# Layer-0 pre-norm fed from a host-transposed input, with retimed output weights, head rescaling and post-norm tail

A Trainium2 kernel in Tile, reviewed for correctness before it was run.

## The reference

~~~python
import math
import jax, jax.numpy as jnp
from jax import lax
import numpy as np
D_MODEL = 1024
BATCH = 1
SEQ = 2048
DEPTH = 2
DEC_BATCH = 1
DEC_SEQ = 512
PAST_LEN = 128
MIX_WIDTH = D_MODEL
POOL_WIDTH = MIX_WIDTH // 2
ATTN_WIDTH = MIX_WIDTH - POOL_WIDTH
POOL_WINDOWS = (2, 4, 8, 16)
N_POOL_GROUPS = len(POOL_WINDOWS)
POOL_GROUP_DIM = POOL_WIDTH // N_POOL_GROUPS
DIFF_HEAD_DIM = 64
N_HEADS = ATTN_WIDTH // (2 * DIFF_HEAD_DIM)
V_HEAD_DIM = 2 * DIFF_HEAD_DIM
ROPE_THETA = 10000.0
Q_BLOCK = 128
NORM_EPS = 1e-6
SUBLN_EPS = 1e-5
IN_WIDTH = 2 * POOL_WIDTH + 4 * ATTN_WIDTH
SPLIT_POINTS = (POOL_WIDTH, 2 * POOL_WIDTH, 2 * POOL_WIDTH + ATTN_WIDTH,
                2 * POOL_WIDTH + 2 * ATTN_WIDTH, 2 * POOL_WIDTH + 3 * ATTN_WIDTH)
kernel_name = "hybrid_pool_diffattn_encoder"
def rms_norm(x, g, eps=NORM_EPS):
    xf = x.astype(jnp.float32)
    y = xf * lax.rsqrt(jnp.mean(xf * xf, axis=-1, keepdims=True) + eps)
    return (y * g.astype(jnp.float32)).astype(x.dtype)
def rope(x, S):
    dh = x.shape[-1]
    pos = jnp.arange(S, dtype=jnp.float32)
    inv_freq = ROPE_THETA ** (-jnp.arange(0, dh, 2, dtype=jnp.float32) / dh)
    ang = pos[:, None] * inv_freq[None, :]
    cos = jnp.concatenate([jnp.cos(ang), jnp.cos(ang)], -1)[None, :, None, None, :].astype(x.dtype)
    sin = jnp.concatenate([jnp.sin(ang), jnp.sin(ang)], -1)[None, :, None, None, :].astype(x.dtype)
    x1, x2 = jnp.split(x, 2, axis=-1)
    return x * cos + jnp.concatenate([-x2, x1], axis=-1) * sin
def multiscale_pool(u, pool_w, pool_scale):
    B, S, _ = u.shape
    uf = u.astype(jnp.float32).reshape(B, S, N_POOL_GROUPS, POOL_GROUP_DIM)
    cs = jnp.concatenate([jnp.zeros((B, 1, N_POOL_GROUPS, POOL_GROUP_DIM), jnp.float32),
                          jnp.cumsum(uf, axis=1)], axis=1)
    t = jnp.arange(S)
    means = []
    for g, w in enumerate(POOL_WINDOWS):
        lo = jnp.clip(t - w // 2, 0, S)
        hi = jnp.clip(t - w // 2 + w, 0, S)
        csg = cs[:, :, g]
        s = jnp.take(csg, hi, axis=1) - jnp.take(csg, lo, axis=1)
        means.append(s / (hi - lo).astype(jnp.float32)[None, :, None])
    diff = (jnp.stack(means, axis=2) - uf).astype(u.dtype)
    out = jnp.einsum('bsgc,gcd->bsgd', diff, pool_w).reshape(B, S, POOL_WIDTH)
    return out * pool_scale
def diff_attention(q, k, v, lam, subln_g, lambda_init):
    B, S, H, _, dh = q.shape
    nblk = S // Q_BLOCK
    qb = q.reshape(B, nblk, Q_BLOCK, H, 2, dh).transpose(1, 0, 2, 3, 4, 5)
    scale = dh ** -0.5
    def block(qblk):
        s = jnp.einsum('bqhcd,bkhcd->bhcqk', qblk, k,
                       preferred_element_type=jnp.float32) * scale
        p = jax.nn.softmax(s, axis=-1)
        a = p[:, :, 0] - lam * p[:, :, 1]
        return jnp.einsum('bhqk,bkhe->bqhe', a.astype(v.dtype), v)
    o = lax.map(block, qb)
    o = o.transpose(1, 0, 2, 3, 4).reshape(B, S, H, V_HEAD_DIM)
    o = rms_norm(o, subln_g, SUBLN_EPS) * (1.0 - lambda_init)
    return o.reshape(B, S, ATTN_WIDTH)
def layer(x, l, pre_g, w_in, pool_w, pool_scale, lq1, lk1, lq2, lk2, subln_g, w_out, post_g):
    B, S, _ = x.shape
    h = rms_norm(x, pre_g)
    proj = h @ w_in
    u, zp, q, k, v, za = jnp.split(proj, SPLIT_POINTS, axis=-1)
    pool_out = multiscale_pool(u, pool_w, pool_scale) * jax.nn.silu(zp)
    q = rope(q.reshape(B, S, N_HEADS, 2, DIFF_HEAD_DIM), S)
    k = rope(k.reshape(B, S, N_HEADS, 2, DIFF_HEAD_DIM), S)
    v = v.reshape(B, S, N_HEADS, V_HEAD_DIM)
    lambda_init = 0.8 - 0.6 * math.exp(-0.3 * l)
    lam = (jnp.exp(jnp.sum(lq1.astype(jnp.float32) * lk1.astype(jnp.float32)))
           - jnp.exp(jnp.sum(lq2.astype(jnp.float32) * lk2.astype(jnp.float32)))
           + lambda_init)
    attn_out = diff_attention(q, k, v, lam, subln_g, lambda_init) * jax.nn.silu(za)
    y = jnp.concatenate([pool_out, attn_out], axis=-1) @ w_out
    return x + rms_norm(y, post_g)
def trunk(x, pre_norm_g, w_in, pool_w, pool_scale, lambda_q1, lambda_k1,
          lambda_q2, lambda_k2, subln_g, w_out, post_norm_g):
    for l in range(DEPTH):
        x = layer(x, l, pre_norm_g[l], w_in[l], pool_w[l], pool_scale[l],
                  lambda_q1[l], lambda_k1[l], lambda_q2[l], lambda_k2[l],
                  subln_g[l], w_out[l], post_norm_g[l])
    return x
def setup_inputs(seed: int = 0) -> dict:
    key = jax.random.key(seed)
    ks = jax.random.split(key, 14)
    f32 = jnp.float32
    return {
        "x_prompt": jax.random.normal(ks[0], (BATCH, SEQ, D_MODEL), f32),
        "x_sample": jax.random.normal(ks[1], (DEC_BATCH, DEC_SEQ, D_MODEL), f32),
        "pre_norm_g": 1.0 + 0.02 * jax.random.normal(ks[2], (DEPTH, D_MODEL), f32),
        "w_in": jax.random.normal(ks[3], (DEPTH, D_MODEL, IN_WIDTH), f32) * D_MODEL ** -0.5,
        "pool_w": jax.random.normal(ks[4], (DEPTH, N_POOL_GROUPS, POOL_GROUP_DIM, POOL_GROUP_DIM), f32) * POOL_GROUP_DIM ** -0.5,
        "pool_scale": 1.0 + 0.02 * jax.random.normal(ks[5], (DEPTH, POOL_WIDTH), f32),
        "lambda_q1": 0.1 * jax.random.normal(ks[6], (DEPTH, DIFF_HEAD_DIM), f32),
        "lambda_k1": 0.1 * jax.random.normal(ks[7], (DEPTH, DIFF_HEAD_DIM), f32),
        "lambda_q2": 0.1 * jax.random.normal(ks[8], (DEPTH, DIFF_HEAD_DIM), f32),
        "lambda_k2": 0.1 * jax.random.normal(ks[9], (DEPTH, DIFF_HEAD_DIM), f32),
        "subln_g": 1.0 + 0.02 * jax.random.normal(ks[10], (DEPTH, V_HEAD_DIM), f32),
        "w_out": jax.random.normal(ks[11], (DEPTH, MIX_WIDTH, D_MODEL), f32) * MIX_WIDTH ** -0.5,
        "post_norm_g": 1.0 + 0.02 * jax.random.normal(ks[12], (DEPTH, D_MODEL), f32),
    }
def reference(x_prompt, x_sample, pre_norm_g, w_in, pool_w, pool_scale, lambda_q1, lambda_k1,
              lambda_q2, lambda_k2, subln_g, w_out, post_norm_g):
    y_prompt = trunk(x_prompt, pre_norm_g, w_in, pool_w, pool_scale, lambda_q1, lambda_k1,
                     lambda_q2, lambda_k2, subln_g, w_out, post_norm_g)
    y_sample = trunk(x_sample, pre_norm_g, w_in, pool_w, pool_scale, lambda_q1, lambda_k1,
                     lambda_q2, lambda_k2, subln_g, w_out, post_norm_g)
    return (y_prompt, y_sample)
_drawn_inputs = setup_inputs
def setup_inputs(seed=0):
    import zlib
    import numpy as np
    out = dict(_drawn_inputs(seed))
    spreads = {}
    factors = {'pool_scale': 3.444, 'lambda_q2': 2.851, 'subln_g': 3.72, 'post_norm_g': 2.752}
    for name, (base, spread) in spreads.items():
        noise = np.random.default_rng([zlib.crc32(name.encode()), seed]).standard_normal(out[name].shape)
        drawn = base * np.exp(spread * noise) if base else spread * noise
        out[name] = __import__('jax').numpy.asarray(drawn.astype(out[name].dtype))
    for name, factor in factors.items():
        out[name] = (out[name] * factor).astype(out[name].dtype)
    return out
~~~

## The kernel before

This version passed the check below.

Parts that the change does not touch are left out, as marked.

~~~python
import math
from contextlib import ExitStack
import numpy as np
import concourse.bass as bass
import concourse.tile as tile
from concourse import mybir
from concourse._compat import with_exitstack
from concourse.masks import make_identity
F32 = mybir.dt.float32
F32R = mybir.dt.float32r
BF16 = mybir.dt.bfloat16
AF = mybir.ActivationFunctionType
ALU = mybir.AluOpType
AX = mybir.AxisListType
PSUM = bass.MemoryType.PSUM
DRAM = bass.MemoryType.DRAM
P = 128
D = 1024
KT = D // P
DEPTH = 2
H = 4
DH = 64
GROUPS = 4
WINDOWS = (2, 4, 8, 16)
NORM_EPS = 1e-6
SUBLN_EPS = 1e-5
TB = 512
QB = 256
HALO = 8
FILL = 6
AGAIN = 2
RAW = 6
FAST = 1
SLOW = 3
LATER = 8
ONE = 2
PREP = 12
FIRST = 14
LAST = 10
PAD = 18 * 1024
WGAP = 3
LAGS = (1, 3, 3, 1, 4)
QUICK = (0, 1, 1, 0, 0)
EARLY = ("u", "zp")
COLS = {"u": 0, "zp": 512, "q": 1024, "k": 1536, "v": 2048, "za": 2560}
KINDS = ("u", "zp", "k", "v", "q", "za")
def f32(ap):
    return ap.bitcast(F32)
@with_exitstack
def trunk_kernel(ctx: ExitStack, tc: tile.TileContext, a, outs):
    nc = tc.nc
    streams = [
        dict(n="p", S=2048, x=a["x_prompt"], y=outs[0]),
        dict(n="s", S=512, x=a["x_sample"], y=outs[1]),
    ]
    const = ctx.enter_context(tc.tile_pool(name="const", bufs=1))
    small = ctx.enter_context(tc.tile_pool(name="small", bufs=8))
    dram = ctx.enter_context(tc.tile_pool(name="dram", bufs=1, space=DRAM))
    psum = ctx.enter_context(tc.tile_pool(name="psum", bufs=1, space=PSUM))
    BANKS = {"sc": 4, "tr": 2, "ot": 1, "mm": 1}
    taken = dict.fromkeys(BANKS, 0)
    def bank(tag):
        taken[tag] += 1
        return psum.tile([P, TB], F32, name=f"{tag}{taken[tag] % BANKS[tag]}")
    def sbuf(name, bufs, side="left"):
        return tc.tile_pool(name=name, bufs=bufs, side=side, reuse_waits="tile")
    ident = const.tile([P, P], F32, name="ident")
    make_identity(nc, ident)
    ones = const.tile([P, P], F32R, name="ones")
    onef = const.tile([P, 1], F32, name="onef")
    nc.vector.memset(onef, 1.0)
    nc.vector.tensor_copy(ones, onef.to_broadcast([P, P]))
    mhalf = const.tile([P, 8], F32, name="mhalf")
    nc.vector.memset(mhalf, -0.5)
    minus = const.tile([P, 1], F32, name="minus")
    nc.vector.memset(minus, -1.0)
    efix = const.tile([P, GROUPS, 2 * HALO], F32, name="efix")
    for st in streams:
        n, S = st["n"], st["S"]
        st["rstat"] = const.tile([P, S // P, H], F32, name=f"rstat_{n}")
        st["ks"] = [dram.tile([2, 2, 32, 2, 2, S], F32, name=f"ks_{n}{i}") for i in range(2)]
        st["qs"] = [dram.tile([2, 2, 32, 2, 2, S], F32, name=f"qs_{n}{i}") for i in range(2)]
        st["vs"] = [[dram.tile([P, S // P, P], F32, name=f"vs_{n}{h}{i}") for i in range(2)] for h in range(H)]
        st["gs"] = [dram.tile([P, S], F32, name=f"gs_{n}{h}") for h in range(H)]
        st["zs"] = [dram.tile([P, S], F32, name=f"zs_{n}{g}") for g in range(GROUPS)]
        st["us"] = [dram.tile([P, S], F32, name=f"us_{n}{g}") for g in range(GROUPS)]
        st["mp"] = dram.tile([P, GROUPS, 2, S], F32, name=f"mp_{n}")
        st["mh"] = dram.tile([P, H, S], F32, name=f"mh_{n}")
        st["xs"] = dram.tile([S, D], F32, name=f"xs_{n}")
        st["ys"] = dram.tile([S, D], F32, name=f"ys_{n}")
    pr, sa = streams
    def split(hi, lo, src, hi_eng, lo_eng):
        if hi_eng is nc.scalar:
            nc.scalar.activation(hi, src, AF.Copy)
# ... lines 95 to 99 left out
    def layer_consts(l, c, p):
# ... lines 101 to 103 left out
        lt = p["t"].tile([P, 4 * P], F32, name="ra")[:, : 4 * DH].rearrange("p (i n) -> p i n", i=4)
        for i, k in enumerate(("lambda_q1", "lambda_k1", "lambda_q2", "lambda_k2")):
            nc.sync.dma_start(lt[:, i, :], a[k][l : l + 1, :].to_broadcast([P, DH]))
        prod = p["t"].tile([P, 4 * P], F32, name="rb")[:, : 2 * DH].rearrange("p (i n) -> p i n", i=2)
        nc.vector.tensor_tensor(prod, lt[:, 0::2, :], lt[:, 1::2, :], op=ALU.mult)
        dots = const.tile([P, 2], F32, name="dots")
        nc.vector.reduce_sum(dots, prod, axis=AX.X)
        ex = const.tile([P, 2], F32, name="ex")
        nc.scalar.activation(ex, dots, AF.Exp)
        nlam = const.tile([P, 1], F32, name="nlam")
        nc.vector.tensor_tensor(nlam, ex[:, 1:2], ex[:, 0:1], op=ALU.subtract)
        nc.vector.tensor_scalar(nlam, nlam, -lam_init, None, op0=ALU.add)
        c["nlam"] = nlam
        sg = const.tile([P, 1], F32, name="sg")
        nc.sync.dma_start(sg, a["subln_g"][l, :].rearrange("(p o) -> p o", o=1))
        nc.vector.tensor_scalar(sg, sg, 0.5 * (1.0 - lam_init), None, op0=ALU.mult)
        c["sg"] = sg
        psc = const.tile([P, GROUPS], F32, name="psc")
        nc.sync.dma_start(psc, a["pool_scale"][l, :].rearrange("(g p) -> p g", p=P))
        nc.vector.tensor_scalar(psc, psc, 0.5, None, op0=ALU.mult)
        c["psc"] = psc
        pwr = p["t"].tile([P, GROUPS * P], F32, name="t1").rearrange("p (g n) -> p g n", g=GROUPS)
        nc.sync.dma_start(pwr, a["pool_w"][l].rearrange("g c d -> c g d"))
        c["pwh"] = const.tile([P, GROUPS, P], F32R, name="pwh")
        c["pwl"] = const.tile([P, GROUPS, P], F32R, name="pwl")
        split(c["pwh"], c["pwl"], pwr, nc.gpsimd, nc.gpsimd)
    def norm_block(l, c, st, tb, ht, xp, hts, early, free=lambda: True, more=None, slow=0):
        src = st["x"] if l == 0 else st["xs"]
        xs, rss = [], []
        def load(t):
            x = (more if t < 3 else xp).tile([P, D], F32, name="xt")
            r0 = tb * TB + t * P
            nc.sync.dma_start(x, src[r0 : r0 + P, :])
            if st is pr and tb == t == 0:
                nc.sync.dma_start(c["gpre"], a["pre_norm_g"][l : l + 1, :].to_broadcast([P, D]))
            xs.append(x)
        def stat(t):
            junk = xp.tile([P, D], BF16, name="junk", bufs=1)
            ss = small.tile([P, 1], F32, name="ss")
            nc.scalar.activation(junk, xs[t], AF.Square, accum_out=ss)
            nc.vector.tensor_scalar(ss, ss, 1.0 / D, NORM_EPS, op0=ALU.mult, op1=ALU.add)
            rs = small.tile([P, 1], F32, name="rs")
            nc.gpsimd.tensor_tensor(rs, ss, mhalf[:, :1], op=ALU.pow)
            rss.append(rs)
        def scale(t):
            nc.vector.scalar_tensor_tensor(xs[t], xs[t], rss[t], c["gpre"], op0=ALU.mult, op1=ALU.mult)
        def turn(t, k0):
            ps = bank("tr")
            for k in range(4):
                nc.tensor.transpose(ps[:, k * P : (k + 1) * P], xs[t][:, (k0 + k) * P : (k0 + k + 1) * P], ident)
            dst = (slice(None), slice(k0, k0 + 4), slice(t * P, (t + 1) * P))
            split(hi[dst], lo[dst], ps.rearrange("p (k n) -> p k n", k=4), nc.scalar, nc.vector)
        def pause(n):
            for _ in range(n):
                yield
        def begin():
            hts[st["n"], tb] = hi, lo, cs = [
                ht().tile([P, n, TB], d, name=name) for name, n, d in (("hth", KT, F32R), ("htl", KT, F32R), ("cs", 2, F32))
            ]
            nc.sync.dma_start(cs, a["rope"][:, :, tb * TB : (tb + 1) * TB])
            return hi, lo
        if early:
            for t in range(4):
                load(t)
                yield from pause(early)
                stat(t)
                yield from pause(early + 1)
                scale(t)
                yield
            while not free():
                yield
            hi, lo = begin()
            for t in range(4):
                for k0 in (0, 4):
                    turn(t, k0)
                    yield from pause(1 + slow)
            return
        for t in range(4):
            load(t)
        yield
        hi, lo = begin()
        yield from pause(2)
        if l == tb == 0:
            steps = [(stat, 0), (scale, 0), (stat, 1), (scale, 1), (stat, 2), (turn, 0, 0), (turn, 0, 4), (scale, 2), (stat, 3)]
            steps += [(turn, 1, 0), (turn, 1, 4), (scale, 3), (turn, 2, 0), (turn, 2, 4), (turn, 3, 0), (turn, 3, 4)]
        else:
            steps = [(stat, 0), (stat, 1), (scale, 0), (stat, 2), (scale, 1), (turn, 0, 0), (turn, 0, 4), (stat, 3), (scale, 2)]
            steps += [(turn, 1, 0), (turn, 1, 4), (scale, 3), (turn, 2, 0), (turn, 2, 4), (turn, 3, 0), (turn, 3, 4)]
        for step in steps:
            step[0](*step[1:])
            if step[0] is not stat:
                yield
    def load_raw(l, job, half, p):
        raw = p["wr"].tile([P, 4, 256], F32, name="wr")
        nc.sync.dma_start(raw, a["w_in"][l, 2 * KINDS.index(job[0]) + job[1], :, 4 * half : 4 * half + 4, :])
        return raw
    def load_w(raw, p, hi_eng, lo_eng, later=None):
        wh = p["w"].tile([P, 4, 256], F32R, name="wh")
        wl = p["w"].tile([P, 4, 256], F32R, name="wl")
        if later is None:
            split(wh, wl, raw, hi_eng, lo_eng)
        else:
            later.append(lambda: split(wh, wl, raw, hi_eng, lo_eng))
        return wh, wl
    def project(st, tb, kind, pair, w, ht, p, tag, halfway):
        hh, hl, cs = ht
        sl = slice(tb * TB, (tb + 1) * TB)
        if kind == "v":
            for t2 in range(2):
                ps = bank(tag)
                for j in range(2):
                    ts = slice((2 * t2 + j) * P, (2 * t2 + j + 1) * P)
                    for k in range(KT):
                        for i, (h, m) in enumerate(((hh, 0), (hl, 0), (hh, 1))):
                            nc.tensor.matmul(ps[:, j * 256 : (j + 1) * 256], lhsT=h[:, k, ts], rhs=w[k // 4][m][:, k % 4, :], start=k + i == 0, stop=k == KT - 1 and i == 2)
# ... lines 219 to 222 left out
                def store(ps=ps, t0=tb * 4 + 2 * t2):
                    r = p["t"].tile([P, TB], F32, name="ra")
                    nc.scalar.activation(r, ps, AF.Copy)
                    yield
                    hl2 = p["t"].tile([P, 2, TB], F32R, name="hl")
# ... lines 228 to 248 left out
    def evacuate(st, sl, kind, pair, sub, ps, cs, raws, p):
        h = 2 * pair + sub
        if kind == "u":
            o = p["t"].tile([P, TB], F32, name="ra")
# ... lines 253 to 255 left out
        if kind in ("za", "zp"):
            th = p["t"].tile([P, TB], F32, name="rb")
            nc.scalar.activation(th, ps, AF.Tanh, scale=0.5)
            o = p["t"].tile([P, TB], F32, name="ra")
# ... lines 260 to 265 left out
        r = p["t"].tile([P, TB], F32, name="ra" if sub == 0 else "rb")
# ... lines 267 to 272 left out
        for x, (r1, r2, op) in enumerate(((raws[0], raws[1], ALU.subtract), (raws[1], raws[0], ALU.add))):
            t1 = p["t"].tile([P, TB], F32, name="t1")
            t2 = p["t"].tile([P, TB], F32, name="t2")
# ... lines 276 to 280 left out
            hl2 = p["t"].tile([P, 2, TB], F32R, name="hl")
# ... lines 282 to 284 left out
            yield
    def stream(l, jobs, nxt, hts, p, hook, later):
        def load(j, raw):
            if j == 1:
                return load_w(raw, p, nc.scalar, nc.vector, later)
# ... lines 290 to 304 left out
    def pool_block(c, st, tb, u_p, t_p, tag):
        S = st["S"]
        for g, w in enumerate(WINDOWS):
            u = u_p.tile([P, TB + 2 * HALO], F32, name="u", bufs=1)
# ... lines 309 to 315 left out
            z = u_p.tile([P, TB], F32, name="z", bufs=1)
            nc.sync.dma_start(z, st["zs"][g][:, tb * TB : (tb + 1) * TB])
            j0, cur, step = HALO - w // 2, u, 1
            while step < w:
                n = TB + w - 2 * step
                nx = u_p.tile([P, TB + 2 * HALO], F32, name="sum")
# ... lines 322 to 332 left out
            df = u_p.tile([P, TB], F32, name="df", bufs=1)
            nc.vector.scalar_tensor_tensor(df, cur[:, j0 : j0 + TB], 1.0 / w, u[:, HALO : HALO + TB], op0=ALU.mult, op1=ALU.subtract)
            yield
            d = u_p.tile([P, 2, TB], F32R, name="dhl", bufs=1)
# ... lines 337 to 343 left out
            mx = u_p.tile([P, TB], F32, name="df", bufs=1)
            nc.vector.scalar_tensor_tensor(mx, ps, c["psc"][:, g : g + 1], z, op0=ALU.mult, op1=ALU.mult)
            yield
            hl = t_p.tile([P, 2, TB], F32R, name="hl")
            split(hl[:, 0], hl[:, 1], mx, nc.scalar, nc.vector)
            nc.sync.dma_start(st["mp"][:, g, :, tb * TB : (tb + 1) * TB], f32(hl))
    def attention(c, p, po, fill):
        EH = 2 * TB
        def load_head(st, h):
            S = st["S"]
            n = min(S, EH)
            if n < EH:
                k = po["kv"].tile([P, 2, TB], F32R, name="k")
# ... lines 357 to 359 left out
                v = po["kv"].tile([P, 2, S // P, P], F32R, name="v")
# ... lines 361 to 366 left out
            for m in range(2):
                for c0 in range(0, S, n):
                    t = p["k"].tile([P, EH], F32R, name="ks")
# ... lines 370 to 373 left out
            for c0 in range(0, S, n):
                for i in range(2):
                    t = p["v"].tile([P, 8, P], F32R, name="v")
# ... lines 377 to 379 left out
        def load_q(st, h, qb):
            q = p["q"].tile([P, 2, 2, QB], F32R, name="q")
# ... lines 382 to 393 left out
        def peak(s, ch):
            if s["nch"] == 1:
                s["nm"] = small.tile([P, 1], F32, name="nm")
                nc.vector.tensor_reduce(s["nm"], s["ps"][ch], axis=AX.X, op=ALU.max, negate=True)
                return
            if ch == 0:
                s["mx"] = small.tile([P, 4], F32, name="mx")
            nc.vector.reduce_max(s["mx"][:, ch : ch + 1], s["ps"][ch], axis=AX.X)
            if ch == s["nch"] - 1:
                s["nm"] = small.tile([P, 1], F32, name="nm")
                nc.vector.tensor_reduce(s["nm"], s["mx"][:, : s["nch"]], axis=AX.X, op=ALU.max, negate=True)
        def expo(s, ch):
            m = s["m"]
            if ch == 0 and m == 0:
                s["b"]["z"][s["qt"]] = small.tile([P, 2, 4], F32, name="zc", bufs=16)
            if s["nch"] == 1:
                if s["qt"] == 0:
                    s["b"][f"e{m}"] = p[f"e{m}"].tile([P, EH], F32, name=f"e{m}")
                s["e"].append(s["b"][f"e{m}"][:, s["qt"] * TB : (s["qt"] + 1) * TB])
            elif ch % 2 == 0:
                s["e"].append(p[f"e{m}"].tile([P, EH], F32, name=f"e{m}"))
            dst = s["e"][ch // 2][:, ch % 2 * TB : (ch % 2 + 1) * TB]
            nc.scalar.activation(dst, s["ps"][ch], AF.Exp, bias=s["nm"], accum_out=s["b"]["z"][s["qt"]][:, m, ch : ch + 1])
        def combine(b, qt):
# ... lines 418 to 420 left out
            r1 = small.tile([P, 1], F32, name="r1")
            nco = small.tile([P, 1], F32, name="nco")
# ... lines 423 to 431 left out
        def flip(b, unit):
# ... lines 433 to 438 left out
            hi = p["at"].tile([P, 2, QB], F32R, name="ath")
            lo = p["at"].tile([P, 2, QB], F32R, name="atl")
# ... lines 441 to 455 left out
        def finish(b):
            st, h, qb, ot = b["st"], b["h"], b["qb"], b["ot"]
            qs = slice(qb * QB, (qb + 1) * QB)
            sq = p["o"].tile([P, QB], F32, name="sq")
            nc.scalar.activation(sq, ot[:, :QB], AF.Square)
            mt = p["o"].tile([P, QB], F32, name="mt")
# ... lines 462 to 465 left out
            shl = p["o"].tile([P, 2, QB], F32R, name="shl", bufs=2)
# ... lines 467 to 473 left out
        def scales(b, sq, ps):
# ... lines 475 to 478 left out
            v = small.tile([P, 2], F32, name="v")
            nc.vector.reduce_sum(v, sums, axis=AX.X)
            yield
            e2 = small.tile([P, 2], F32, name="e2")
# ... lines 483 to 488 left out
        def block(st, h, qb, ks, vs, q=None):
# ... lines 490 to 492 left out
            b["g"] = p["o"].tile([P, QB], F32, name="g", bufs=2)
            nc.sync.dma_start(b["g"], st["gs"][h][:, qb * QB : (qb + 1) * QB])
            for qt in range(2):
                for m in range(2):
                    b["sets"].append(dict(b=b, qt=qt, m=m, nch=nch, ps=[], e=[]))
            jobs = [(s, ch) for s in b["sets"] for ch in range(nch)]
            for i in range(0, len(jobs), 4):
                yield jobs[i : i + 4]
        def blocks():
            nq, ns = pr["S"] // QB, sa["S"] // QB
            ahead = None
            for h in range(H):
                kv = load_head(pr, h)
                for qb in range(nq):
                    yield from block(pr, h, qb, *kv[:2], kv[2] if qb == 0 else None)
                    if h == H - 1:
                        n = qb
                        if qb == nq - 1:
                            fill.last()
                        if qb == 0:
                            fill.all()
                            ahead = load_head(sa, 0)
                        if n % ns == 0:
                            skv = ahead
                        if qb == nq - 1:
                            fill.first(1)
                        yield from block(sa, n // ns, n % ns, *skv)
                        if n % ns == 0 and n // ns + 1 < H:
                            ahead = load_head(sa, n // ns + 1)
        units, flipped, done, closing, summing = [], [], [], [], []
        pend, later = [], []
        src = blocks()
        nxt = next(src)
        live = [0, 0]
        step, scaling, finishing, left = 0, [], [], []
        while True:
            need = [sum(s["m"] == m and ch % 2 == 0 and (s["nch"] > 1 or s["qt"] == 0) for s, ch in nxt) for m in range(2)]
            jobs = nxt if live[0] + need[0] <= 8 and live[1] + need[1] <= 3 else []
            if not (nxt or pend or later or units or flipped or finishing or scaling or summing):
                return left
            def turn():
                if units:
                    b, u = units.pop(0)
# ... lines 536 to 542 left out
            flipped.clear()
            early = late = None
            for g in scaling:
                next(g)
# ... lines 547 to 590 left out
            if early:
                values(*early)
            if not (nxt or pend):
                summing, closing = summing + closing, []
            scaling = [scales(*squares(*args)) for args in summing]
# ... lines 596 to 599 left out
            if jobs:
                live = [live[0] + need[0], live[1] + need[1]]
                nxt = next(src, [])
    terms = ((0, "h"), (1, "h"), (0, "l"))
    halves = [slice(nh * TB, (nh + 1) * TB) for nh in range(2)]
    def load_rows(l, k, pool):
        raw = pool.tile([P, D], F32, name="wor")
        nc.sync.dma_start(raw, a["w_out"][l, k * P : (k + 1) * P, :])
        return raw
    def load_wout(l, p, wo, ks, raws, pools):
        for k in ks:
            raw = raws.pop(0)
            wp = p["wop" if k < GROUPS else "woa"]
            wo["h", k] = wp.tile([P, D], F32R, name=f"woh{k}")
            wo["l", k] = wp.tile([P, D], F32R, name=f"wol{k}")
            if k < GROUPS:
                split(wo["h", k], wo["l", k], raw, nc.scalar, nc.vector)
            else:
                for ns in halves:
                    for _ in range(WGAP):
                        yield
                    split(wo["h", k][:, ns], wo["l", k][:, ns], raw[:, ns], nc.scalar, nc.gpsimd)
            if k + 2 < KT:
                raws.append(load_rows(l, k + 2, pools[k % 2]))
            if k < GROUPS:
                yield
    def pool_products(ps, wo, mix, ts, ns):
        for g in range(GROUPS):
            for i, (m, w) in enumerate(terms):
                nc.tensor.matmul(ps, lhsT=mix[:, g, m, ts], rhs=wo[w, g][:, ns], start=g + i == 0, stop=g == GROUPS - 1 and i == 2)
                if (g, i) != (GROUPS - 1, 2):
                    yield
    def load_mix(st, t0, n, pool):
        mix = pool.tile([P, GROUPS, 2, n], F32R, name="mixp")
        src = st["mp"][:, :, :, t0 : t0 + n].rearrange("p k i n -> p (k i) n")
        nc.sync.dma_start(f32(mix).rearrange("p k i n -> p (k i) n"), src)
        return mix
    def pooled_outputs(wo, p):
        todo = [(st, t) for st in streams for t in range(st["S"] // P)]
        mixes = []
        for i in range(len(todo)):
            for st, t in todo[len(mixes) : i + 2]:
                mixes.append(load_mix(st, t * P, P, p["mixp"]))
            st, t = todo[i]
            for nh, ns in enumerate(halves):
                ps = bank("mm")
                yield from pool_products(ps, wo, mixes[i], slice(0, P), ns)
                def store(ps=ps, st=st, t=t, ns=ns):
                    o = p["yo"].tile([P, TB], F32, name="yo")
                    nc.scalar.activation(o, ps, AF.Copy)
                    nc.sync.dma_start(st["ys"][t * P : (t + 1) * P, ns], o)
                    return
                    yield
                yield store()
            yield True
    def drop(q):
        if q and next(q[0], q) is q:
            q.pop(0)
    def each(q):
        q[:] = [g for g in q if next(g, q) is not q]
    def spread(ps, st, t):
        for h in range(H):
            wide = st["rstat"][:, t, h : h + 1].to_broadcast([P, P])
            nc.tensor.transpose(ps[:, h * P : (h + 1) * P], wide, ident)
    def rescale(ps, src, m, hl, lo_eng):
        nc.vector.tensor_tensor(m, ps.rearrange("p (h n) -> p h n", h=H), src, op=ALU.mult)
        split(hl[:, 0], hl[:, 1], m, nc.scalar, lo_eng)
    def head_products(ps, hl, wo, ns):
        todo = [(hl[:, m, h, :], wo[w, GROUPS + h]) for h in range(H) for m, w in terms]
        for i, (lhsT, w) in enumerate(todo):
            nc.tensor.matmul(ps, lhsT=lhsT, rhs=w[:, ns], start=i == 0, stop=i == len(todo) - 1)
            yield i
    def phase3(l, wo, scaling, pairs, early, ready, ph, mixed, kept, es, nxt):
        if not nxt:
            es.enter_context(sbuf("pad", 1)).tile([P, PAD], F32, name="pad")
        y_p = es.enter_context(sbuf("y", 6))
        d_p, m_p = ph["d"], ph["m"]
        gpost = y_p.tile([P, D], F32, name="gpost", bufs=1)
        nc.sync.dma_start(gpost, a["post_norm_g"][l : l + 1, :].to_broadcast([P, D]))
        order = [(st, t) for st in streams for t in range(st["S"] // P)]
        tiles = []
        def load(st, t):
            s = dict(st=st, t=t, hl=ready.get((st["n"], t)), y=y_p.tile([P, D], F32, name="y"))
# ... lines 683 to 685 left out
            if key not in pairs:
                pairs[key] = d_p.tile([P, H, 2 * P], F32, name="mixh")
                nc.sync.dma_start(pairs[key], st["mh"][:, :, t0 : t0 + 2 * P])
            s["h"] = pairs[key][:, :, t % 2 * P : (t % 2 + 1) * P]
            tiles.append(s)
        def scale(s):
            if s["hl"] is not None:
                return
            ps = bank("mm")
            spread(ps, s["st"], s["t"])
            yield
            s["hl"] = m_p.tile([P, 2, H, P], F32R, name="hl")
            rescale(ps, s["h"], m_p.tile([P, H, P], F32, name="mixs"), s["hl"], nc.gpsimd)
            yield
        def products(s):
            done = early.get((s["st"]["n"], s["t"]))
            for nh, ns in enumerate(halves):
                if done:
                    ps = done[nh]
                else:
                    ps = bank("sc")
                    for i in head_products(ps, s["hl"], wo, ns):
                        if i % 3 == 2:
                            yield
                nc.vector.tensor_tensor(s["y"][:, ns], ps, s["y"][:, ns], op=ALU.add)
                if fast(s):
                    posts.append(post_half(s, ns))
                    next(posts[-1])
            if not fast(s):
                posts.append(post(s["st"], s["t"], s))
        def fast(s):
            return not nxt and len(tiles) == len(order) and any(s is x for x in tiles[-FAST:])
        def post_half(s, ns):
            st, t, y = s["st"], s["t"], s["y"]
            if ns.start == 0:
                s["sy"] = small.tile([P, 2], F32, name="sy2")
            junk = y_p.tile([P, D], BF16, name="junk", bufs=1)
            nc.scalar.activation(junk[:, ns], y[:, ns], AF.Square, accum_out=s["sy"][:, ns.start // TB : ns.start // TB + 1])
            nc.vector.tensor_tensor(y[:, ns], y[:, ns], gpost[:, ns], op=ALU.mult)
            yield
            if ns.start:
                ss = small.tile([P, 1], F32, name="sy")
                nc.gpsimd.tensor_tensor(ss, s["sy"][:, 0:1], s["sy"][:, 1:2], op=ALU.add)
                nc.gpsimd.tensor_scalar(ss, ss, 1.0 / D, NORM_EPS, op0=ALU.mult, op1=ALU.add)
                rs = small.tile([P, 1], F32, name="ry")
                nc.gpsimd.tensor_tensor(rs, ss, mhalf[:, :1], op=ALU.pow)
                for ns in halves:
                    nc.vector.scalar_tensor_tensor(y[:, ns], y[:, ns], rs, s["x"][:, ns], op0=ALU.mult, op1=ALU.add)
                    nc.sync.dma_start(st["y"][t * P : (t + 1) * P, ns], y[:, ns])
        def post(st, t, s):
            def pause(n):
                for _ in range(n):
                    yield
            y = s["y"]
            lags = LAGS if nxt or len(tiles) < len(order) or s is not tiles[-2] else QUICK
            yield from pause(lags[0])
            junk = y_p.tile([P, D], BF16, name="junk", bufs=1)
            ss = small.tile([P, 1], F32, name="sy")
            nc.scalar.activation(junk, y, AF.Square, accum_out=ss)
            yield from pause(lags[1])
            nc.gpsimd.tensor_scalar(ss, ss, 1.0 / D, NORM_EPS, op0=ALU.mult, op1=ALU.add)
            rs = small.tile([P, 1], F32, name="ry")
            nc.gpsimd.tensor_tensor(rs, ss, mhalf[:, :1], op=ALU.pow)
            yield from pause(lags[2])
            nc.vector.scalar_tensor_tensor(y, y, rs, gpost, op0=ALU.mult, op1=ALU.mult)
            yield from pause(lags[3])
            nc.gpsimd.tensor_tensor(y, y, s["x"], op=ALU.add)
            yield from pause(lags[4])
            dst = st["y"] if l == DEPTH - 1 else st["xs"]
            (nc.scalar if lags is LAGS else nc.sync).dma_start(dst[t * P : (t + 1) * P, :], y)
        posts = []
        for x in order[:3]:
            load(*x)
        for g in scaling:
            next(g, None)
        scaling = []
        for s in tiles[:2]:
            for _ in scale(s):
                pass
        for n in range(len(order)):
            if n + 3 < len(order):
                load(*order[n + 3])
            s = tiles[n]
            s["x"] = y_p.tile([P, D], F32, name="xr", bufs=2)
            nc.sync.dma_start(s["x"], (s["st"]["x"] if l == 0 else s["st"]["xs"])[s["t"] * P : (s["t"] + 1) * P, :])
            if n + 2 < len(order):
                scaling.append(scale(tiles[n + 2]))
            for _ in products(tiles[n]):
                each(posts)
                drop(scaling)
                if nxt and n >= PREP:
                    nxt.prepare()
        mixed.close()
        kept.close()
# ... lines 780 to 782 left out
    ORDERED = {mybir.EngineType.PE, mybir.EngineType.Activation, mybir.EngineType.DVE, mybir.EngineType.Pool}
    class Layer:
        def __init__(self, l):
            self.l = l
            self.base, self.extra, self.first = ExitStack(), ExitStack(), ExitStack()
            self.p = open_pools(self.base, "left", x=2, hta=1)
            self.more = self.extra.enter_context(sbuf("more", 3))
            self.c = {"gpre": self.more.tile([P, D], F32, name="gpre", bufs=1)}
            w0 = self.first.enter_context(sbuf("w0", 2))
            self.hts, self.norms, self.waiting, self.unused, self.w0 = {}, [], set(), set(), []
            two = [(pr, 2), (pr, 3)]
            jobs = [(kind, pair, [(pr, 0), (pr, 1)], "sc") for kind in KINDS for pair in range(2)]
            jobs[0][2].pop()
            jobs.insert(AGAIN, (*jobs[0][:2], [(pr, 1)], "sc"))
            self.n1 = len(jobs)
            jobs += [(kind, pair, two + [(sa, 0)] if kind in EARLY else two, "sc") for kind in KINDS for pair in range(2)]
            self.n2 = len(jobs)
            jobs += [(kind, pair, [(sa, 0)], "mm") for kind in KINDS if kind not in EARLY for pair in range(2)]
            self.jobs = jobs
            self.unused.add("hta")
            self.norm(pr, 0, "hta", 2 if l else 0, SLOW)
            self.steps = self.begin(dict(w=w0, wr=w0))
        def begin(self, pw):
            def load(half):
                return load_raw(self.l, self.jobs[0], half, pw)
            def steps(n):
                for _ in range(n):
                    drop(self.norms)
                    yield
            if self.l == 0:
                drop(self.norms)
                raws = [load(0), load(1)]
                for raw in raws:
                    yield from steps(8)
# ... lines 817 to 825 left out
        def prepare(self):
            next(self.steps)
        def norm(self, st, tb, ht, early, slow=0):
            def run():
                yield from norm_block(
                    self.l, self.c, st, tb, lambda: self.p[ht], self.p["x"], self.hts, early, lambda: ht in self.unused, self.more, slow
                )
                self.waiting.discard((st["n"], tb))
            self.waiting.add((st["n"], tb))
            self.norms.append(run())
        def run(self, posts, before):
# ... lines 837 to 857 left out
            def hook(j, n):
                if (j, n) in starts:
                    starts[j, n]()
                if j < n2:
                    st, tb = jobs[j][2][n]
                    while (st["n"], tb) in self.waiting:
                        drop(norms)
            products = stream(l, jobs, self.w0, self.hts, p, hook, later)
# ... lines 866 to 914 left out
            def follow():
                if slow and ("l", GROUPS - 1) in wo:
                    drop(slow)
                if tails:
                    tails[0][1] += 1
                    if next(tails[0][0], tails) is tails:
                        tails.pop(0)
            def fill(n):
                if not raws and not po:
                    raws.append(load_rows(l, 0, pa["raw"]))
# ... lines 925 to 939 left out
            def fill_all():
                while not po:
                    empty()
                    fill(6)
                    empty()
                    while tails and not po:
                        follow()
            def output_weights():
# ... lines 948 to 950 left out
                po.update(open_pools(aux, "right", wop=1, yo=2, mixp=2))
                rows = pa["raw"], po["wor"]
                raws.append(load_rows(l, 1, po["wor"]))
                tails.append([load_wout(l, po, wo, range(GROUPS), raws, rows), 0])
                slow.append(load_wout(l, po, wo, range(GROUPS, KT), raws, rows))
                products.append(pooled_outputs(wo, po))
            products = [products]
            def mix_ahead():
                while slow:
                    drop(slow)
                t = po["wor"].tile([P, D], F32, name="wor")
                pairs["p", 0] = t.rearrange("p (h n) -> p h n", h=H)
                nc.sync.dma_start(pairs["p", 0], pr["mh"][:, :, : 2 * P])
            def first_outputs():
                def prepare(t, m, hl):
                    ps = bank("tr")
                    spread(ps, pr, t)
                    rescale(ps, pairs["p", t // 2 * 2 * P][:, :, t % 2 * P : (t % 2 + 1) * P], m, hl, nc.vector)
                    ready["p", t] = hl
                    yield
                def multiply(t):
                    early["p", t] = []
                    for ns in halves:
                        ps = bank("sc")
                        early["p", t].append(ps)
                        for _ in head_products(ps, ready["p", t], wo, ns):
                            yield
                m = po["yo"].tile([P, TB], F32, name="yo").rearrange("p (h n) -> p h n", h=H)
                yield from prepare(0, m, pa["raw"].tile([P, 2, H, P], F32R, name="wor"))
# ... lines 980 to 982 left out
                pairs["p", 2 * P] = ph["d"].tile([P, H, 2 * P], F32, name="mixh")
                nc.sync.dma_start(pairs["p", 2 * P], pr["mh"][:, :, 2 * P : 4 * P])
                for t in range(2):
                    yield from prepare(t + 1, ph["m"].tile([P, H, P], F32, name="mixs"), ph["m"].tile([P, 2, H, P], F32R, name="hl"))
                    yield from multiply(t)
            early, ready, ph, mixed, first = {}, {}, {}, ExitStack(), first_outputs()
            def fill_first(n):
                if n > 2 and (products or tails or fresh):
                    return
                for _ in range(n):
# ... lines 993 to 1018 left out
def rope_table(S):
# ... lines 1020 to 1023 left out
    return np.tile(np.repeat(t, 2, axis=0), (2, 1, 1))
# ... lines 1025 to 1042 left out
_INS = [
    "x_prompt", "x_sample", "pre_norm_g", "w_in", "pool_w", "pool_scale", "lambda_q1", "lambda_k1",
    "lambda_q2", "lambda_k2", "subln_g", "w_out", "post_norm_g",
]
def kernel(**inputs):
    import concourse.bacc as _bacc
    import concourse.tile as _tile
    from concourse.bass_utils import run_bass_kernel_spmd as _run
    nc = _bacc.Bacc("TRN2", target_bir_lowering=False, num_devices=1)
    arrays, args = {}, {}
    def add(name, arr):
        arr = np.ascontiguousarray(arr)
        arrays[f"in_{name}"] = arr
        args[name] = nc.dram_tensor(f"in_{name}", arr.shape, mybir.dt.from_np(arr.dtype), kind="ExternalInput").ap()
    for name in _INS:
        arr = np.asarray(inputs[name])
        if name in ("x_prompt", "x_sample"):
            arr = arr[0]
        if name == "w_in":
            arr = lay_w_in(arr)
        add(name, arr)
    add("rope", rope_table(2048))
    add("efix", edge_table())
    outs = [
        nc.dram_tensor(f"out_{n}", (s, D), F32, kind="ExternalOutput").ap() for n, s in (("p", 2048), ("s", 512))
    ]
    with _tile.TileContext(nc) as tc:
        trunk_kernel(tc, args, outs)
    r = _run(nc, [arrays], core_ids=[0])
    return tuple(r.results[0][f"out_{n}"][None] for n in ("p", "s"))
~~~

## The change

In layer 0 the normalised activations no longer go through eight PE transposes per 128 rows. The host also supplies `xT`, row tiles are used only for the sums of squares, and the four `rs` columns are transposed once into a PSUM row that scales the transposed input together with `gT`. The change also halves the low-part work of `load_wout` between VectorE and GpSimd and separates `rescale` from its split. It alternates phase-3 scaling between the `mm` and `ot` banks, retimes the post-norm stages, and takes the last tile's gain product out of place.

~~~diff
--- before.py
+++ after.py
@@ -38,10 +38,10 @@
 FIRST = 14
 LAST = 10
 PAD = 18 * 1024
 WGAP = 3
-LAGS = (1, 3, 3, 1, 4)
-QUICK = (0, 1, 1, 0, 0)
+LAGS = (1, 3, 7, 1, 3)
+QUICK = (0, 1, 7, 1, 0)
 EARLY = ("u", "zp")
 COLS = {"u": 0, "zp": 512, "q": 1024, "k": 1536, "v": 2048, "za": 2560}
 KINDS = ("u", "zp", "k", "v", "q", "za")
 def f32(ap):
@@ -49,10 +49,10 @@
 @with_exitstack
 def trunk_kernel(ctx: ExitStack, tc: tile.TileContext, a, outs):
     nc = tc.nc
     streams = [
-        dict(n="p", S=2048, x=a["x_prompt"], y=outs[0]),
-        dict(n="s", S=512, x=a["x_sample"], y=outs[1]),
+        dict(n="p", S=2048, x=a["x_prompt"], xT=a["xT_prompt"], y=outs[0]),
+        dict(n="s", S=512, x=a["x_sample"], xT=a["xT_sample"], y=outs[1]),
     ]
     const = ctx.enter_context(tc.tile_pool(name="const", bufs=1))
     small = ctx.enter_context(tc.tile_pool(name="small", bufs=8))
     dram = ctx.enter_context(tc.tile_pool(name="dram", bufs=1, space=DRAM))
@@ -133,9 +133,9 @@
         def load(t):
             x = (more if t < 3 else xp).tile([P, D], F32, name="xt")
             r0 = tb * TB + t * P
             nc.sync.dma_start(x, src[r0 : r0 + P, :])
-            if st is pr and tb == t == 0:
+            if st is pr and tb == t == 0 and l:
                 nc.sync.dma_start(c["gpre"], a["pre_norm_g"][l : l + 1, :].to_broadcast([P, D]))
             xs.append(x)
         def stat(t):
             junk = xp.tile([P, D], BF16, name="junk", bufs=1)
@@ -161,8 +161,46 @@
                 ht().tile([P, n, TB], d, name=name) for name, n, d in (("hth", KT, F32R), ("htl", KT, F32R), ("cs", 2, F32))
             ]
             nc.sync.dma_start(cs, a["rope"][:, :, tb * TB : (tb + 1) * TB])
             return hi, lo
+        def load_turned(i):
+            x = (more if i < 3 else xp).tile([P, 2, TB], F32, name="xt")
+            nc.sync.dma_start(x, st["xT"][tb, :, 2 * i : 2 * i + 2, :])
+            turned.append(x)
+        if l == 0:
+            turned = []
+            first = not early
+            for t in range(4):
+                load(t)
+                if not first:
+                    yield from pause(early)
+                    stat(t)
+                    yield from pause(2)
+                    load_turned(t)
+            yield
+            if first:
+                nc.sync.dma_start(c["gT"], a["pre_norm_g"][l, :].rearrange("(k p) -> p k", p=P), allow_slow_non_contiguous=True)
+                for t in range(4):
+                    stat(t)
+                    load_turned(t)
+                    yield
+            else:
+                yield from pause(10)
+            while not free():
+                yield
+            hi, lo = begin()
+            ps = bank("tr")
+            for t in range(4):
+                nc.tensor.transpose(ps[:, t * P : (t + 1) * P], rss[t].to_broadcast([P, P]), ident)
+            yield
+            for k in range(KT):
+                x = turned[k // 2][:, k % 2, :]
+                nc.vector.scalar_tensor_tensor(x, x, c["gT"][:, k : k + 1], ps, op0=ALU.mult, op1=ALU.mult)
+                if not first:
+                    yield
+                split(hi[:, k, :], lo[:, k, :], x, nc.scalar, nc.vector)
+                yield from pause(1 + slow)
+            return
         if early:
             for t in range(4):
                 load(t)
                 yield from pause(early)
@@ -182,14 +220,10 @@
             load(t)
         yield
         hi, lo = begin()
         yield from pause(2)
-        if l == tb == 0:
-            steps = [(stat, 0), (scale, 0), (stat, 1), (scale, 1), (stat, 2), (turn, 0, 0), (turn, 0, 4), (scale, 2), (stat, 3)]
-            steps += [(turn, 1, 0), (turn, 1, 4), (scale, 3), (turn, 2, 0), (turn, 2, 4), (turn, 3, 0), (turn, 3, 4)]
-        else:
-            steps = [(stat, 0), (stat, 1), (scale, 0), (stat, 2), (scale, 1), (turn, 0, 0), (turn, 0, 4), (stat, 3), (scale, 2)]
-            steps += [(turn, 1, 0), (turn, 1, 4), (scale, 3), (turn, 2, 0), (turn, 2, 4), (turn, 3, 0), (turn, 3, 4)]
+        steps = [(stat, 0), (stat, 1), (scale, 0), (stat, 2), (scale, 1), (turn, 0, 0), (turn, 0, 4), (stat, 3), (scale, 2)]
+        steps += [(turn, 1, 0), (turn, 1, 4), (scale, 3), (turn, 2, 0), (turn, 2, 4), (turn, 3, 0), (turn, 3, 4)]
         for step in steps:
             step[0](*step[1:])
             if step[0] is not stat:
                 yield
@@ -516,8 +550,10 @@
                             skv = ahead
                         if qb == nq - 1:
                             fill.first(1)
                         yield from block(sa, n // ns, n % ns, *skv)
+                        if qb == nq - 1:
+                            fill.first(1)
                         if n % ns == 0 and n // ns + 1 < H:
                             ahead = load_head(sa, n // ns + 1)
         units, flipped, done, closing, summing = [], [], [], [], []
         pend, later = [], []
@@ -612,9 +648,11 @@
             wp = p["wop" if k < GROUPS else "woa"]
             wo["h", k] = wp.tile([P, D], F32R, name=f"woh{k}")
             wo["l", k] = wp.tile([P, D], F32R, name=f"wol{k}")
             if k < GROUPS:
-                split(wo["h", k], wo["l", k], raw, nc.scalar, nc.vector)
+                nc.scalar.activation(wo["h", k], raw, AF.Copy)
+                for ns, eng in zip(halves, (nc.vector, nc.gpsimd)):
+                    eng.tensor_tensor(wo["l", k][:, ns], raw[:, ns], f32(wo["h", k])[:, ns], op=ALU.subtract)
             else:
                 for ns in halves:
                     for _ in range(WGAP):
                         yield
@@ -660,11 +698,10 @@
     def spread(ps, st, t):
         for h in range(H):
             wide = st["rstat"][:, t, h : h + 1].to_broadcast([P, P])
             nc.tensor.transpose(ps[:, h * P : (h + 1) * P], wide, ident)
-    def rescale(ps, src, m, hl, lo_eng):
+    def rescale(ps, src, m):
         nc.vector.tensor_tensor(m, ps.rearrange("p (h n) -> p h n", h=H), src, op=ALU.mult)
-        split(hl[:, 0], hl[:, 1], m, nc.scalar, lo_eng)
     def head_products(ps, hl, wo, ns):
         todo = [(hl[:, m, h, :], wo[w, GROUPS + h]) for h in range(H) for m, w in terms]
         for i, (lhsT, w) in enumerate(todo):
             nc.tensor.matmul(ps, lhsT=lhsT, rhs=w[:, ns], start=i == 0, stop=i == len(todo) - 1)
@@ -690,13 +727,15 @@
             tiles.append(s)
         def scale(s):
             if s["hl"] is not None:
                 return
-            ps = bank("mm")
+            ps = bank(("mm", "ot")[s["t"] % 2])
             spread(ps, s["st"], s["t"])
             yield
             s["hl"] = m_p.tile([P, 2, H, P], F32R, name="hl")
-            rescale(ps, s["h"], m_p.tile([P, H, P], F32, name="mixs"), s["hl"], nc.gpsimd)
+            m = m_p.tile([P, H, P], F32, name="mixs")
+            rescale(ps, s["h"], m)
+            split(s["hl"][:, 0], s["hl"][:, 1], m, nc.scalar, nc.gpsimd)
             yield
         def products(s):
             done = early.get((s["st"]["n"], s["t"]))
             for nh, ns in enumerate(halves):
@@ -720,25 +759,27 @@
             if ns.start == 0:
                 s["sy"] = small.tile([P, 2], F32, name="sy2")
             junk = y_p.tile([P, D], BF16, name="junk", bufs=1)
             nc.scalar.activation(junk[:, ns], y[:, ns], AF.Square, accum_out=s["sy"][:, ns.start // TB : ns.start // TB + 1])
-            nc.vector.tensor_tensor(y[:, ns], y[:, ns], gpost[:, ns], op=ALU.mult)
+            g = s.setdefault("g", [])
+            g.append(m_p.tile([P, TB], F32, name="mixs"))
+            nc.vector.tensor_tensor(g[-1], y[:, ns], gpost[:, ns], op=ALU.mult)
             yield
             if ns.start:
                 ss = small.tile([P, 1], F32, name="sy")
                 nc.gpsimd.tensor_tensor(ss, s["sy"][:, 0:1], s["sy"][:, 1:2], op=ALU.add)
                 nc.gpsimd.tensor_scalar(ss, ss, 1.0 / D, NORM_EPS, op0=ALU.mult, op1=ALU.add)
                 rs = small.tile([P, 1], F32, name="ry")
                 nc.gpsimd.tensor_tensor(rs, ss, mhalf[:, :1], op=ALU.pow)
-                for ns in halves:
-                    nc.vector.scalar_tensor_tensor(y[:, ns], y[:, ns], rs, s["x"][:, ns], op0=ALU.mult, op1=ALU.add)
+                for ns, yg in zip(halves, g):
+                    nc.vector.scalar_tensor_tensor(y[:, ns], yg, rs, s["x"][:, ns], op0=ALU.mult, op1=ALU.add)
                     nc.sync.dma_start(st["y"][t * P : (t + 1) * P, ns], y[:, ns])
         def post(st, t, s):
             def pause(n):
                 for _ in range(n):
                     yield
             y = s["y"]
-            lags = LAGS if nxt or len(tiles) < len(order) or s is not tiles[-2] else QUICK
+            lags = LAGS if nxt or len(tiles) < len(order) or s is not tiles[-1 - FAST] else QUICK
             yield from pause(lags[0])
             junk = y_p.tile([P, D], BF16, name="junk", bufs=1)
             ss = small.tile([P, 1], F32, name="sy")
             nc.scalar.activation(junk, y, AF.Square, accum_out=ss)
@@ -786,9 +827,9 @@
             self.l = l
             self.base, self.extra, self.first = ExitStack(), ExitStack(), ExitStack()
             self.p = open_pools(self.base, "left", x=2, hta=1)
             self.more = self.extra.enter_context(sbuf("more", 3))
-            self.c = {"gpre": self.more.tile([P, D], F32, name="gpre", bufs=1)}
+            self.c = {"gpre": self.more.tile([P, D], F32, name="gpre", bufs=1)} if l else {"gT": const.tile([P, KT], F32, name="gT")}
             w0 = self.first.enter_context(sbuf("w0", 2))
             self.hts, self.norms, self.waiting, self.unused, self.w0 = {}, [], set(), set(), []
             two = [(pr, 2), (pr, 3)]
             jobs = [(kind, pair, [(pr, 0), (pr, 1)], "sc") for kind in KINDS for pair in range(2)]
@@ -964,9 +1005,11 @@
             def first_outputs():
                 def prepare(t, m, hl):
                     ps = bank("tr")
                     spread(ps, pr, t)
-                    rescale(ps, pairs["p", t // 2 * 2 * P][:, :, t % 2 * P : (t % 2 + 1) * P], m, hl, nc.vector)
+                    rescale(ps, pairs["p", t // 2 * 2 * P][:, :, t % 2 * P : (t % 2 + 1) * P], m)
+                    yield
+                    split(hl[:, 0], hl[:, 1], m, nc.scalar, nc.vector)
                     ready["p", t] = hl
                     yield
                 def multiply(t):
                     early["p", t] = []
@@ -1060,8 +1103,10 @@
             arr = arr[0]
         if name == "w_in":
             arr = lay_w_in(arr)
         add(name, arr)
+        if name in ("x_prompt", "x_sample"):
+            add(name.replace("x_", "xT_"), arr.reshape(-1, TB, KT, P).transpose(0, 3, 2, 1))
     add("rope", rope_table(2048))
     add("efix", edge_table())
     outs = [
         nc.dram_tensor(f"out_{n}", (s, D), F32, kind="ExternalOutput").ap() for n, s in (("p", 2048), ("s", 512))
~~~

## The check

The check is the build for the chip, then a run in the instruction-level simulator with its race detector on. The run must end, and the outputs must be finite and agree with the reference within bounds. The ways it can end:

A. it passes
B. a data race: two accesses to the same memory (SBUF, PSUM or DRAM) that nothing orders, a PSUM bank conflict among them
C. a semaphore race: a wait that different increments can meet, or an increment or clear that is not ordered with a wait and can change what the wait sees
D. deadlock or hang: instructions wait on each other for ever, whether the build finds the cycle, the simulator stops, or the run times out
E. NaN or inf turns up in an output or on the way
F. wrong values: finite, but they differ from the reference by more than the check allows
G. a read of memory that was never written or still holds another tile's data, or an access out of bounds
H. the build refuses the kernel: no space, an operand or instruction that the hardware rules do not allow, or a check of the builder such as low-precision accumulation
I. the chip stops the program with an error

## The review, before the run

**Layout and arithmetic.** `arr.reshape(-1, TB, KT, P).transpose(0, 3, 2, 1)` gives [block, p, k, token]. `st["xT"][tb, :, 2 * i : 2 * i + 2, :]` is therefore [P, 2, TB], and `turned[k // 2][:, k % 2, :]` is feature `k*P+p`. This matches `gT` loaded as `"(k p) -> p k"`. Transposing `rss[t].to_broadcast([P, P])` puts token n's scale in column n of every partition, a form `spread` already uses. The product is x·g·rs, and the split remains hi on ScalarE and lo on VectorE. The new `scalar_tensor_tensor` has one PSUM tensor input; the Trainium skill's PSUM page allows no more than one.

**`xt` slots.** `more` has 3 and `xp` has 2.
- Later blocks write x0, T0, x1, T1, x2, T2. T1 takes x0's slot after `stat(0)`, x2 takes x1's, and T2 takes x2's. x3 and T3 fill `xp`.
- The first block loads x0..x3, then each T waits only for a `stat` already emitted.
- Norm generators run one at a time through `drop`, so there is no cycle.

**`tr` bank held over the k loop.** `ps` now lives across many yields. Norms are sequential. The second-stage `u`/`zp` jobs need `(sa, 0)`, so layer-0 norms finish before attention uses `tr`. A pool block using `tr` meanwhile could block VectorE behind its own later reads, and its tag is not shown.

**`free()` in the first block.** `hta` enters `unused` in `__init__`, so the wait passes. The block now takes about 38 yields. `run` drops the norms until none is left before the first job, which finishes it before use.

**`gpre`/`gT`.** Layer 0 never reaches `scale` or the `gpre` load, and layer 1 still has both.

**Post lags.** `LAGS` sums to 15, so a post finishes on its 16th call. An ordinary tile gives 8 calls, so post n ends inside iteration n+2. At `load(n+6)` the live `y` tiles are n+1..n+6, exactly six.

Tiles 0 and 1 come from `early` and give no calls, so `load(6)` precedes the rest of post 0. That post needs nothing later on the sync queue. The old lags had the same crossing.

`xr` has 2 buffers. x(n+2) waits for post n's Pool add at call 13, which needs only x(n). There is no cycle.

**`prepare` over a yield.** The PSUM bank is read before the yield; for tile 0, `m`, a `yo` slot, stays held. The next `fill.first(1)` follows one four-job sample block. A pooled store comes every 12 fill steps, so two further `yo` allocations in that gap are unlikely.

**Phase-3 banks.** `ot` is used only after attention has returned. Tile orders the new writer after the last reader, and parity alternates from p15 to s0.

**`load_wout`.** The halves are disjoint, both read `raw` and the finished hi, and all operands are SBUF.

**Least trusted: `post_half`.** `g` holds two `mixs` tiles from `m_p`. The second half's continuation reads them after `mixed.close()`, because products end at the final `next(posts[-1])`. Releases follow all accessors: `xr` tiles are already read after a later tile of their slot has been written in code order. No pool appears to open over that memory in the last layer. A builder check on closed pools would refuse it. Two `mixs` slots are needed at once. `hl` in the same pool already needs at least two, and neither name overrides `bufs`.

**Build.** `allow_slow_non_contiguous=True` is new and must be a real argument. `gT` adds 32 bytes per partition to `const`.

**Numerics.** Only fp32 multiplication order changes. The tail's y·g, then times rs plus x, equals the old formula.

Chances: A 75%, B 2%, C 1%, D 7%, E 1%, F 3%, G 3%, H 7%, I 1%.

Forecast: A

## The result

The version passed the check. It also gave the right result on a Trainium2 chip.

## Why

The version passed the check and gave the right result on a chip. The changed places hold for the following reasons.

**`xt` slots in layer 0.** `more` has three slots. In the interleaved branch the writes into it run x0, T0, x1, T1, x2, T2. T1 can take x0's slot, x2 can take x1's, and T2 can take x2's. Each needs only a `stat(t)` that stands earlier in the code, because `load_turned(t)` follows it. At the end T0, T1 and T2 fill the pool, and x3 and T3 fill the two slots of `xp`. Loading all four row tiles before any `stat` also fits, as the first block does. Loading the four `turned` tiles before the `stat` calls would make T0 wait for a slot whose reader comes later in the code; `stat(0)` needs nothing from T0, but whether that order builds is not run.

**The scale row.** `nc.tensor.transpose(ps[:, t * P : (t + 1) * P], rss[t].to_broadcast([P, P]), ident)` puts token n's factor in column n of every partition. The host layout [block, p, k, token] and `"(k p) -> p k"` for `gT` name the same feature, `k*P+p`. The `rs` tag has eight slots and one block holds four. A wrong axis order in the `transpose(0, 3, 2, 1)` would change the shape; a layout of the same shape with another feature order, such as `reshape(-1, TB, P, KT).transpose(0, 2, 3, 1)`, would give finite wrong values (neither run).

**The `tr` bank.** `ps` is now read by eight `scalar_tensor_tensor` instructions spread over many yields. Tile frees it after the last one. A second user of the same `tr` name, placed inside that span and followed on VectorE by work that needs it, would stand ahead of the readers that free the bank. The passing run shows that no such placement stalls; the lines that choose the pool block's tag are not printed.

**Post lags.** An ordinary tile's products yield four times per half, so `each(posts)` is called eight times per tile. `LAGS` sums to 15, so a post ends on its 16th call, the last of iteration n+2. `load(n+6)` comes at the start of iteration n+3, with y(n+1) to y(n+6) in six slots. A sum of 16 would put post n's store behind that load in code order. Whether this would only wait is not run, but tile 0 already makes such a crossing, because the products of tile 1 yield nothing. So does `xr`: x(n+2) is requested before post n's Pool add at call 13. In both cases the holder's remaining work needs nothing from the waiter.

**The quick tile.** `QUICK` now sums to 9, so that post ends on its tenth call. The last tile gives eight. Its gain product, residual add and store therefore fall after `mixed.close()`, where with the old values it ended on the third call. It reads `y`, `gpost` and `xr` from `y_p` and `rs` from `small`, pools which that close is not seen to touch.

**The fast tile.** Both `mixs` tiles in `g` must be live together, since the final loop reads them in turn. With one slot, the second product would wait on VectorE for a reader that stands behind it on VectorE. The pass implies two slots. The reads come after `mixed.close()`; the build accepted this, and nothing printed reuses that memory. Writing `g[-1]` instead of `y` also removes the wait of the product on ScalarE's `Square` of the same half.

**Weights.** The two halves of `wo["l", k]` are disjoint, and both read hi after ScalarE has written it.

No run with a part left out is shown, so which of these margins are tight in practice is not settled. Nor is any gain in time.

## On a chip

The simulator pass alone does not show that real engine timing and fp32 rounding give the same result; here the chip run gave the right values. It says nothing on speed, and this rests only on the stated result.

## The review in hindsight

The forecast was right. The step that decided it was to write out the slots trip by trip ("T1 takes x0's slot after `stat(0)`, x2 takes x1's, and T2 takes x2's") and to count post calls against six `y` slots.

There are two real gaps. The lag count covered only `LAGS`. `QUICK` went from ending on the third call to the tenth, past the eight calls that the last tile gives, so that post too now runs on after `mixed.close()`. Its tiles come from `y_p` and `small`, which that close is not seen to touch, but the review did not look. The four live `rs` tiles against eight slots were also not counted.

"two further `yo` allocations in that gap are unlikely" leans on likelihood. A firmer argument was at hand: `yo` has two slots, `m` holds one, and a pooled store can free the other through its own DMA, without waiting for `m`.

## What to carry to other kernels

When stage delays in a software pipeline change, count for each set of delays the call on which the last stage runs, and compare it with the slot count and with the points where pools are closed. Do this for the tail's special values as well as for the ordinary ones. When a tile is made to live across yields, list what may take its slot in between, and check that the work which frees it does not stand behind that taker on an in-order engine.
